# A change to a kernel

A Trainium2 kernel in raw Bass. Each change is traced through the code before it is run; then its result is given, and at the end why.

## The inputs

From the reference program:

~~~python
D_MODEL = 1024
BATCH = 1
SEQ = 4096
DEPTH = 2
N_A_LAYERS = DEPTH // 2
N_B_LAYERS = DEPTH - N_A_LAYERS
POOL_WINDOWS = (2, 4, 8, 16)
N_POOL_GROUPS = len(POOL_WINDOWS)
POOL_GROUP = D_MODEL // N_POOL_GROUPS
MAX_POOL = max(POOL_WINDOWS)
HEAD_DIM = 64
N_Q_HEADS = D_MODEL // HEAD_DIM
N_KV_HEADS = 4
Q_PER_KV = N_Q_HEADS // N_KV_HEADS
WINDOW = 128
BLOCK = 128
ROPE_THETA = 10000.0
N_GROUPS = 4
EXPERTS_PER_GROUP = 8
N_EXPERTS = N_GROUPS * EXPERTS_PER_GROUP
TOP_K_IN_GROUP = 2
D_EXPERT = 512
PLE_DIM = 256
EPS = 1e-6
kernel_name = 'yoco_pool_swa_sink_hier_moe_ple'
_drawn_inputs = setup_inputs
def setup_inputs(seed: int = 0) -> dict:
    key = jax.random.key(seed)
    ks = jax.random.split(key, 32)
    f32 = jnp.float32
    def nrm(k, shape, scale):
        return jax.random.normal(k, shape, f32) * scale
    D = D_MODEL
    QD = N_Q_HEADS * HEAD_DIM
    KD = N_KV_HEADS * HEAD_DIM
    positions = (jnp.arange(SEQ, dtype=jnp.int32)[None, :]
                 + jax.random.randint(ks[2], (BATCH, 1), 0, 1024, dtype=jnp.int32))
    return {
        'x': nrm(ks[0], (BATCH, SEQ, D), 1.0),
        'p': nrm(ks[1], (DEPTH, BATCH, SEQ, PLE_DIM), 1.0),
        'positions': positions,
        'g_mix': 1.0 + nrm(ks[3], (DEPTH, D), 0.05),
        'g_ffn': 1.0 + nrm(ks[4], (DEPTH, D), 0.05),
        'pool_w': nrm(ks[5], (N_A_LAYERS, N_POOL_GROUPS, POOL_GROUP, POOL_GROUP), POOL_GROUP ** -0.5),
        'pool_scale': 1.0 + nrm(ks[6], (N_A_LAYERS, D), 0.1),
        'g_kv': 1.0 + nrm(ks[7], (D,), 0.05),
        'w_k': nrm(ks[8], (D, KD), D ** -0.5),
        'w_v': nrm(ks[9], (D, KD), D ** -0.5),
        'w_q': nrm(ks[10], (N_B_LAYERS, D, QD), D ** -0.5),
        'w_o': nrm(ks[11], (N_B_LAYERS, QD, D), QD ** -0.5),
        'sinks': nrm(ks[12], (N_B_LAYERS, N_Q_HEADS), 0.5),
        'w_group_router': nrm(ks[13], (DEPTH, D, N_GROUPS), D ** -0.5),
        'b_group_router': nrm(ks[14], (DEPTH, N_GROUPS), 0.01),
        'w_expert_router': nrm(ks[15], (DEPTH, D, N_EXPERTS), D ** -0.5),
        'b_expert_router': nrm(ks[16], (DEPTH, N_EXPERTS), 0.01),
        'w_exp_gate': nrm(ks[17], (DEPTH, N_EXPERTS, D, D_EXPERT), D ** -0.5),
        'w_exp_up': nrm(ks[18], (DEPTH, N_EXPERTS, D, D_EXPERT), D ** -0.5),
        'w_exp_down': nrm(ks[19], (DEPTH, N_EXPERTS, D_EXPERT, D), D_EXPERT ** -0.5),
        'g_ple': 1.0 + nrm(ks[20], (DEPTH, D), 0.05),
        'w_ple_gate': nrm(ks[21], (DEPTH, D, D), D ** -0.5),
        'w_ple_up': nrm(ks[22], (DEPTH, PLE_DIM, D), 0.5 * PLE_DIM ** -0.5),
        'g_final': 1.0 + nrm(ks[23], (D,), 0.05),
    }
def setup_inputs(seed=0):
    import zlib
    import numpy as np
    out = dict(_drawn_inputs(seed))
    spreads = {}
    factors = {'g_kv': 4.008,
     'sinks': 24.594,
     'b_group_router': 3.15,
     'b_expert_router': 2.951,
     'g_ple': 5.188}
    for name, (base, spread) in spreads.items():
        noise = np.random.default_rng([zlib.crc32(name.encode()), seed]).standard_normal(out[name].shape)
        drawn = base * np.exp(spread * noise) if base else spread * noise
        out[name] = __import__('jax').numpy.asarray(drawn.astype(out[name].dtype))
    for name, factor in factors.items():
        out[name] = (out[name] * factor).astype(out[name].dtype)
    return out
~~~

## The kernel

This version passes the check below. Parts that the changes do not touch are left out, as marked.

~~~python
from contextlib import ExitStack
import numpy as np
import concourse.bass as bass
from concourse import mybir
F32 = mybir.dt.float32
BF16 = mybir.dt.bfloat16
I32 = mybir.dt.int32
U32 = mybir.dt.uint32
ALU = mybir.AluOpType
ACT = mybir.ActivationFunctionType
AX_X = mybir.AxisListType.X
P = 128
D = 1024
T = 4096
NT = T // P
KD = D // P
WINDOWS = (2, 4, 8, 16)
POOL_GROUP = D // len(WINDOWS)
TAIL = max(WINDOWS)
HEAD = 64
NQ = 16
NKV = 4
KVW = NKV * HEAD
NGRP = 4
EPG = 8
NE = NGRP * EPG
NLOG = NGRP + NE
F = 512
KF = F // P
PLE = 256
KPLE = PLE // P
EPS = 1e-6
NEG = -1.0e30
# ... lines 34 to 40 stand in the diff
        return
    eng.wait_ge(sem, value)
class Mem:
    def __init__(self, nc, tag, stack):
        self.nc, self.tag, self.stack = nc, tag, stack
        stack.enter_context(nc.cleanup_on_exit())
    def sb(self, name, shape, dt=F32):
        return self.stack.enter_context(self.nc.sbuf_tensor(f"{self.tag}_{name}", shape, dt))
    def ps(self, name, shape, dt=F32):
        return self.stack.enter_context(self.nc.psum_tensor(f"{self.tag}_ps_{name}", shape, dt))
    def sem(self, name):
        return self.nc.alloc_semaphore(f"{self.tag}_{name}")
    def sems(self, names):
        return [self.sem(n) for n in names.split()]
def row(vec):
    n = vec.shape[0]
    return vec.rearrange("(o n) -> o n", o=1).to_broadcast([P, n])
def mm3(pe, out, lhs_hi, lhs_lo, rhs_hi, rhs_lo, first, last):
    pe.matmul(out, lhs_hi, rhs_hi, start=first, stop=False)
    pe.matmul(out, lhs_hi, rhs_lo, start=False, stop=False)
    return pe.matmul(out, lhs_lo, rhs_hi, start=False, stop=last)
def constants_phase(nc, C):
    with ExitStack() as stack:
        m = Mem(nc, "cst", stack)
        keep = m.sb("keep", [P, 4, P])
        count = m.sb("count", [P, P])
        inv_count = m.sb("inv_count", [P, 4, P])
        filled, masked, band_ready = m.sems("filled masked band_ready")
        block = stack.enter_context(nc.Block())
        @block.gpsimd
        def _(pool):
            pool.memset(C.ident[:], 0.0).then_inc(filled, 1)
# ... lines 73 to 109 left out
        def _(dve):
            dve.wait_ge(masked, 17)
            dve.tensor_copy(C.ident_bf[:], C.ident[:]).then_inc(band_ready, 1)
# ... lines 113 to 117 left out
            dve.tensor_tensor(inv_count[:], inv_count[:], keep[:], ALU.mult).then_inc(band_ready, 1)
            dve.wait_ge(band_ready, 7)
            for g, w in enumerate(WINDOWS):
                dve.scalar_tensor_tensor(out=C.band[:, g, :], in0=keep[:, g, :], scalar=1.0 / w, in1=C.ident[:],
                                         op0=ALU.mult, op1=ALU.subtract).then_inc(band_ready, 1)
                dve.tensor_tensor(C.band_first[:, g, :], inv_count[:, g, :], C.ident[:],
                                  ALU.subtract).then_inc(band_ready, 1)
def load_router(nc, sp, A, m_wr, m_bias, layer, loaded):
    with nc.allow_non_contiguous_dma(reason="router columns, once"):
        sp.dma_start(m_wr[:, :, 0:NGRP],
                     A["w_group_router"][layer].rearrange("(k p) n -> p k n", p=P)).then_inc(loaded, 16)
        sp.dma_start(m_wr[:, :, NGRP:NLOG],
                     A["w_expert_router"][layer].rearrange("(k p) n -> p k n", p=P)).then_inc(loaded, 16)
        sp.dma_start(m_bias[:, 0:NGRP], row(A["b_group_router"][layer])).then_inc(loaded, 16)
        sp.dma_start(m_bias[:, NGRP:NLOG], row(A["b_expert_router"][layer])).then_inc(loaded, 16)
def pool_phase(nc, A, C):
    with ExitStack() as stack:
# ... lines 135 to 152 left out
        ps_pool = m.ps("pool", [P, KD, P])
        ps_mix = m.ps("mix", [P, D])
        ps_T = m.ps("T", [P, KD, P])
        ps_log = m.ps("log", [P, 512])
        loaded, folded, w_ready = m.sems("loaded folded w_ready")
        x_loaded, h1_stored, row_stored = ([m.sem(f"{n}{u}") for u in (0, 1)] for n in ("x_ld", "h1_st", "row_st"))
        ssx_done, msx_done, rsx_done, xn_done, pool_done, pooled_done, mix_done, h1_done = m.sems(
            "ssx_done msx_done rsx_done xn_done pool_done pooled_done mix_done h1_done")
        ssh_done, msh_done, rsh_done, hn_done, hi_done, lo_done, T_done, hnT_done, log_done, logits_done = m.sems(
            "ssh_done msh_done rsh_done hn_done hi_done lo_done T_done hnT_done log_done logits_done")
# ... lines 163 to 167 left out
        zeros_done, spare_filled = m.sems("zeros_done spare_filled")
        block = stack.enter_context(nc.Block())
        def steps(eng, step):
            step(0, 0, True, False)
            step(1, 1, True, True)
            with eng.Fori(1, NT // 2) as i:
# ... lines 174 to 177 left out
        def _(sp):
# ... lines 179 to 185 left out
            def step(t, u, mixer, router, more=True):
# ... lines 187 to 190 left out
                if router:
                    sp.wait_ge(lo_done, t)
                    sp.dma_start(row_t[t - 1], hrow[v][:]).then_inc(row_stored[v], 16)
                if mixer:
                    sp.wait_ge(h1_done, t + 1)
                    sp.dma_start(h1_t[t], h1[u][:]).then_inc(h1_stored[u], 16)
                    sp.dma_start(spare_t[t + (MAX_TILES + 1 - NT)], zeros[:]).then_inc(spare_filled, 16)
# ... lines 198 to 200 left out
            with sp.Fori(1, NT // 2 - 1) as i:
# ... lines 202 to 223 left out
        def _(act):
            def step(t, u, mixer, router):
# ... lines 226 to 229 left out
                if mixer:
# ... lines 231 to 235 left out
                    act.activation(xn[u][:], x[u][:], ACT.Copy, scale=rsx[:, u:u + 1]).then_inc(xn_done, 1)
                if router:
                    act.wait_ge(hn_done, t)
                    wait(act, row_stored[v], done(t - 3, v) if not isinstance(t, int) or t >= 3 else 0)
                    act.activation(hrow[v][:, 0:D], hn[v][:], ACT.Copy).then_inc(hi_done, 1)
                if mixer:
                    act.wait_ge(pool_done, t + 1)
                    wait(act, mix_done, t)
                    act.activation(pooled[:], ps_pool[:], ACT.Copy).then_inc(pooled_done, 1)
            steps(act, step)
        @block.vector
        def _(dve):
            dve.wait_ge(loaded, 16 * 8)
            for k in range(KD):
                g = k * P // POOL_GROUP
                dve.scalar_tensor_tensor(out=wpool[:, k, :], in0=wpool[:, k, :], scalar=g_mix[:, k:k + 1],
                                         in1=scale_row[:, g * POOL_GROUP:(g + 1) * POOL_GROUP],
                                         op0=ALU.mult, op1=ALU.mult).then_inc(w_ready, 1)
            def step(t, u, mixer, router):
                v = 1 - u
                if router:
                    dve.wait_ge(ssh_done, t)
                    dve.tensor_scalar(msh[:, v:v + 1], ssh[:, v:v + 1], 1.0 / D, EPS, ALU.mult, ALU.add).then_inc(msh_done, 1)
                if mixer:
                    dve.wait_ge(ssx_done, t + 1)
                    dve.tensor_scalar(msx[:, u:u + 1], ssx[:, u:u + 1], 1.0 / D, EPS, ALU.mult, ALU.add).then_inc(msx_done, 1)
                if router:
                    dve.wait_ge(rsh_done, t)
                    wait(dve, T_done, t - 2)
                    dve.scalar_tensor_tensor(out=hn[v][:], in0=h1[v][:], scalar=rsh[:, v:v + 1], in1=g_ffn[:],
                                             op0=ALU.mult, op1=ALU.mult).then_inc(hn_done, 1)
                    dve.wait_ge(hi_done, t)
                    dve.wait_ge(hn_done, t)
                    dve.tensor_tensor(hrow[v][:, D:2 * D], hn[v][:], hrow[v][:, 0:D], ALU.subtract).then_inc(lo_done, 1)
# ... lines 270 to 272 left out
                if mixer:
                    dve.wait_ge(mix_done, t + 1)
                    wait(dve, h1_stored[u], done(t - 2, u) if not isinstance(t, int) or t >= 2 else 0)
                    dve.tensor_tensor(h1[u][:], ps_mix[:], x[u][:], ALU.add).then_inc(h1_done, 1)
                if router:
                    dve.wait_ge(log_done, t)
                    dve.tensor_tensor(C.logits[:, bass.ds(t - 1, 1), :].rearrange("p a b -> p (a b)"), ps_log[:, 0:NLOG], bias[:],
# ... lines 280 to 282 left out
        def _(pe):
            pe.wait_ge(w_ready, KD)
            def step(t, u, mixer, router):
                v = 1 - u
                if mixer:
                    pe.wait_ge(xn_done, t + 1)
                    wait(pe, pooled_done, t)
                    first = isinstance(t, int) and t == 0
# ... lines 291 to 320 left out
def route_phase(nc, C, layer):
    with ExitStack() as stack:
        m = Mem(nc, f"rt{layer}", stack)
# ... lines 324 to 330 left out
        el = m.sb("el", [P, NT, NE])
# ... lines 332 to 336 left out
        one_hot = [m.sb(f"one_hot{c}", [P, NT, NE]) for c in (0, 1)]
        both = m.sb("both", [P, NT, NE])
        total = m.sb("total", [P, NT, NE])
        scan = [m.sb(f"scan{c}", [P, NT, NE]) for c in (0, 1)]
        tiles_i = m.sb("tiles_i", [P, NE], I32)
        tiles_f = [m.sb(f"tiles_f{c}", [P, NE]) for c in (0, 1, 2)]
        ends_f = m.sb("ends_f", [P, NE + 1])
# ... lines 344 to 351 left out
        is_hi = [m.sb(f"is_hi{c}", [P, B, MAX_TILES], BF16) for c in (0, 1)]
        token = [m.sb(f"token{c}", [P, B, 2, MAX_TILES], BF16) for c in (0, 1)]
        part = m.sb("part", [P, 2, MAX_TILES])
        ps_before = m.ps("before", [P, NT, NE])
        ps_total = m.ps("total", [P, NT, NE])
        ps_token = m.ps("token", [P, 512])
        s, e_in, e_out, ranked, summed, hot_done, token_done = m.sems(
            "dve_step exp_in exp_out ranked summed hot_done token_done")
# ... lines 360 to 367 left out
        def _(pe):
            pe.wait_ge(ranked, 1)
            for h in (0, 1):
                tt = slice(h * NT // 2, (h + 1) * NT // 2)
# ... lines 372 to 374 left out
            for b in range(2 * NT // B):
                pe.wait_ge(hot_done, b + 1)
                for j in range(B):
                    mm = pe.matmul(ps_token[:, 0:2 * MAX_TILES], is_lo[b % 2][:, j, :],
                                   token[b % 2][:, j, :, :].rearrange("p a b -> p (a b)"),
                                   start=b == 0 and j == 0, stop=b == 2 * NT // B - 1 and j == B - 1)
                mm.then_inc(token_done, 1)
        @block.vector
        def _(dve):
# ... lines 384 to 397 left out
            dve.tensor_tensor(ex[:], gl[:, :, 0:NGRP], gmax[:, :, 0:1].to_broadcast([P, NT, NGRP]),
                              ALU.subtract).then_inc(e_in, 1)
# ... lines 400 to 402 left out
            link(dve.tensor_scalar(pen[:], pen[:], -NEG, NEG, ALU.mult, ALU.add))
# ... lines 404 to 412 left out
            dve.tensor_tensor(ediff[:], emax[:, :, 1], emax[:, :, 0], ALU.subtract).then_inc(e_in, 1)
            for c in (0, 1):
                link(dve.tensor_copy(esel[:, c, :], eidx[:, :, c]))
                link(dve.tensor_tensor(one_hot[c][:], C.iota[:, 0:NE].unsqueeze(1).to_broadcast([P, NT, NE]),
                                       esel[:, c, :].unsqueeze(2).to_broadcast([P, NT, NE]), ALU.is_equal))
# ... lines 418 to 422 left out
            link(dve.tensor_tensor(den[:], den[:], esum[:], ALU.mult))
            link(dve.reciprocal(C.gates[:, 0, :], den[:]))
            link(dve.tensor_tensor(C.gates[:, 1, :], C.gates[:, 0, :], ediff[:], ALU.mult))
# ... lines 426 to 442 left out
            while step < NE:
                dve.tensor_copy(tiles_f[1 - b][:, 0:step], tiles_f[b][:, 0:step])
                link(dve.tensor_tensor(tiles_f[1 - b][:, step:NE], tiles_f[b][:, step:NE], tiles_f[b][:, 0:NE - step], ALU.add))
                b, step = 1 - b, 2 * step
            link(dve.memset(ends_f[:, 0:1], 0.0))
            link(dve.tensor_copy(ends_f[:, 1:NE + 1], tiles_f[b][:]))
            link(dve.tensor_copy(C.ends[:], ends_f[0:1, :]))
            link(dve.tensor_tensor(scan[a][:], scan[a][:], total[:], ALU.subtract))
            link(dve.tensor_tensor(scan[a][:], scan[a][:], ps_before[:], ALU.add))
            link(dve.scalar_tensor_tensor(out=scan[a][:], in0=ends_f[:, 0:NE].unsqueeze(1).to_broadcast([P, NT, NE]),
                                          scalar=float(P), in1=scan[a][:], op0=ALU.mult, op1=ALU.add))
            for c in (0, 1):
                link(dve.tensor_tensor(scan[1 - a][:], scan[a][:], one_hot[c][:], ALU.mult))
                link(dve.reduce_sum(slot_f[:, c, :], scan[1 - a][:], axis=AX_X))
            link(dve.tensor_copy(slot_i[:], slot_f[:]))
            link(dve.tensor_scalar(slot_f[:], slot_f[:], float(P), None, ALU.add))
            link(dve.tensor_copy(C.slot_row[:], slot_f[:]))
            flat = slot_i[:].rearrange("p c t -> p (c t)")
            link(dve.tensor_scalar(lo_i[:], flat, P - 1, None, ALU.bitwise_and))
            link(dve.tensor_scalar(hi_i[:], flat, 7, None, ALU.arith_shift_right))
            link(dve.tensor_copy(lo_f[:], lo_i[:]))
            link(dve.tensor_copy(hi_f[:], hi_i[:]))
            for b8 in range(2 * NT // B):
                w = b8 % 2
                cols = slice(b8 * B, (b8 + 1) * B)
                wait(dve, token_done, b8 - 1)
                t0 = b8 * B % NT
                dve.tensor_tensor(is_lo[w][:], C.iota[:].unsqueeze(1).to_broadcast([P, B, P]),
                                  lo_f[:, cols].unsqueeze(2).to_broadcast([P, B, P]), ALU.is_equal)
                link(dve.tensor_tensor(is_hi[w][:], C.iota[:, 0:MAX_TILES].unsqueeze(1).to_broadcast([P, B, MAX_TILES]),
                                       hi_f[:, cols].unsqueeze(2).to_broadcast([P, B, MAX_TILES]), ALU.is_equal))
                dve.tensor_scalar(token[w][:, :, 0, :], is_hi[w][:], C.lane[:, 0:1], None, ALU.mult)
                link(dve.tensor_tensor(token[w][:, :, 1, :], is_hi[w][:],
                                       C.iota[:, t0:t0 + B].unsqueeze(2).to_broadcast([P, B, MAX_TILES]), ALU.mult))
                dve.sem_inc(hot_done, 1)
            dve.wait_ge(token_done, 2 * NT // B)
            link(dve.tensor_copy(part[:].rearrange("p a b -> p (a b)"), ps_token[:, 0:2 * MAX_TILES]))
            link(dve.scalar_tensor_tensor(out=part[:, 0, :], in0=part[:, 1, :], scalar=float(P), in1=part[:, 0, :],
                                          op0=ALU.mult, op1=ALU.add))
            link(dve.tensor_copy(C.slot_token[:], part[:, 0, :]))
# ... lines 483 to 489 stand in the diff
        xrow = m.sb("xrow", [P, 2 * D], BF16)
        xT = m.sb("xT", [P, 2, KD, P], BF16)
        silu = m.sb("silu", [P, F])
        a32 = m.sb("a32", [P, F])
        a = m.sb("a", [P, 2, F], BF16)
# ... lines 495 to 509 stand in the diff
        block = stack.enter_context(nc.Block())
# ... lines 511 to 542 stand in the diff
                with act.Fori(first, end) as k:
                    act.wait_ge(gate_mm, k + 1)
# ... lines 545 to 567 stand in the diff
                pool.sem_inc(token_seen, 1)
                pool.indirect_dma_start(xrow[:], None, C.hn_rows, bass.IndirectOffsetOnAxis(ap=token[:, 0:1], axis=0)).then_inc(gathered, 16)
            def tiles(e):
                first, end = bounds(pool, e)
                with pool.Fori(first, end) as k:
                    pool.wait_ge(xT_mm, k + 1)
                    gather(k + 1)
# ... lines 575 to 611 stand in the diff
                pe.wait_ge(gathered, 16 * k + 16)
                for h in (0, 1):
# ... lines 614 to 645 stand in the diff
def split_weights(nc, C, tag, gains, jobs):
    depth = 4
    with ExitStack() as stack:
        m = Mem(nc, tag, stack)
        width = max(job[2].shape[1] for job in jobs)
        raw = [m.sb(f"raw{i}", [P, width]) for i in range(depth)]
        raw_loaded = [m.sem(f"raw_loaded{i}") for i in range(depth)]
        gain_loaded, gain_done, hi_done, lo_done = m.sems("gain_loaded gain_done hi_done lo_done")
        block = stack.enter_context(nc.Block())
        @block.sync
        def _(sp):
            with nc.allow_non_contiguous_dma(reason="one gain per partition, once"):
                for vec, _, gain in gains:
                    sp.dma_start(gain, vec.rearrange("(k p) -> p k", p=P)).then_inc(gain_loaded, 16)
            for n, (sources, _, hi, _) in enumerate(jobs):
                wait(sp, lo_done, n - depth + 1)
                for parts, rows in sources:
                    sp.dma_start(raw[n % depth][parts, 0:hi.shape[1]], rows).then_inc(raw_loaded[n % depth], 16)
        loads = [0] * depth
        landed = []
        for n, (sources, _, _, _) in enumerate(jobs):
            loads[n % depth] += 16 * len(sources)
            landed.append(loads[n % depth])
        @block.scalar
        def _(act):
            wait(act, gain_done, len(gains))
            for n, (_, gain, hi, _) in enumerate(jobs):
                act.wait_ge(raw_loaded[n % depth], landed[n])
                act.activation(hi, raw[n % depth][:, 0:hi.shape[1]], ACT.Copy,
                               scale=1.0 if gain is None else gain).then_inc(hi_done, 1)
        @block.vector
        def _(dve):
            wait(dve, gain_loaded, 16 * len(gains))
            for _, factor, gain in gains:
                dve.tensor_scalar(gain, gain, factor, None, ALU.mult).then_inc(gain_done, 1)
            wait(dve, gain_done, len(gains))
            for n, (_, gain, hi, lo) in enumerate(jobs):
                dve.wait_ge(hi_done, n + 1)
                src = raw[n % depth][:, 0:hi.shape[1]]
                dve.scalar_tensor_tensor(out=lo, in0=src, scalar=1.0 if gain is None else gain, in1=hi,
                                         op0=ALU.mult, op1=ALU.subtract).then_inc(lo_done, 1)
def rotary_tables(nc, A, C, cos, sin):
# ... lines 688 to 696 left out
    with ExitStack() as stack:
# ... lines 698 to 702 left out
        loaded, step_done, ready = m.sems("loaded step_done ready")
# ... lines 704 to 714 left out
        def _(dve):
# ... lines 716 to 724 left out
            shape = [P, NT, nf]
            link(dve.tensor_tensor(sin[:], pos[:].unsqueeze(2).to_broadcast(shape), inv[:].unsqueeze(1).to_broadcast(shape), ALU.mult))
            link(dve.tensor_scalar(turns[:], sin[:], 1.0 / two_pi, magic, ALU.mult, ALU.add))
            link(dve.tensor_scalar(turns[:], turns[:], -magic, None, ALU.add))
            for c in (c1, c2, c3):
                link(dve.scalar_tensor_tensor(out=sin[:], in0=turns[:], scalar=-c, in1=sin[:], op0=ALU.mult, op1=ALU.add))
            link(dve.tensor_scalar(turns[:], sin[:], float(np.pi / 2), -two_pi, ALU.is_gt, ALU.mult))
# ... lines 732 to 734 left out
def done(t, u):
    return 16 * ((t - u) // 2 + 1) if isinstance(t, int) else t * 8 + (16 - 8 * u)
def combine_phase(nc, A, C, layer, out):
    qkv = layer == 0
    with ExitStack() as stack:
        m = Mem(nc, f"cb{layer}", stack)
# ... lines 741 to 743 left out
        gains = [(A["g_ple"][layer], 1.0, g_ple[:])]
        rows = lambda w, k: [(slice(0, P), w[k * P:(k + 1) * P, :])]
        jobs = [(rows(A["w_ple_gate"][layer], k), g_ple[:, k:k + 1], wg[:, 0, k, :], wg[:, 1, k, :]) for k in range(KD)]
        jobs += [(rows(A["w_ple_up"][layer], k), None, wu[:, 0, k, :], wu[:, 1, k, :]) for k in range(KPLE)]
# ... lines 748 to 760 left out
        split_weights(nc, C, f"cw{layer}", gains, jobs)
# ... lines 762 to 770 left out
        xT = [m.sb(f"xT{u}", [P, 2, KD, P], BF16) for u in (0, 1)]
# ... lines 772 to 786 left out
        ps_x = m.ps("x", [P, 2, KD, P], BF16)
        ps_p = m.ps("p", [P, 2, KPLE, P], BF16)
        ps = [m.ps(f"b{i}", [P, 512]) for i in range(5)]
        ps_gate, ps_up = (ps[0], ps[2]), (ps[1], ps[3])
        ps_q, ps_kv = (ps[4], ps[0]), ps[1]
        g_loaded = m.sem("g_loaded")
        h_ld, p_ld, y_ld, h3_st, o_st = ([m.sem(f"{n}{u}") for u in (0, 1)] for n in ("h_ld", "p_ld", "y_ld", "h3_st", "o_st"))
        slot_done, slot_seen, part_done, h2_done, ss2_done, ms2_done, rs2_done = m.sems("slot_done slot_seen part_done h2_done ss2_done ms2_done rs2_done")
        xh_done, xl_done, ph_done, pl_done, x_mm, xT_done, pT_done = m.sems("xh_done xl_done ph_done pl_done x_mm xT_done pT_done")
        gate_mm, up_mm, th_done, mid_done, h3_done = m.sems("gate_mm up_mm th_done mid_done h3_done")
        ss3_done, ms3_done, rs3_done, x3h_done, x3l_done, x3_mm, x3T_done = m.sems("ss3_done ms3_done rs3_done x3h_done x3l_done x3_mm x3T_done")
        q_mm, kv_mm, v_done, rot_mul, rot_add, o_done, q_st = m.sems("q_mm kv_mm v_done rot_mul rot_add o_done q_st")
        h_t = C.h_mid.rearrange("(t p) d -> t p d", p=P)
        p_t = A["p"][layer].rearrange("b (t p) d -> (b t) p d", p=P)
# ... lines 801 to 805 left out
        def steps(eng, step):
# ... lines 807 to 810 left out
            with eng.Fori(1, NT // 2 - 1) as i:
# ... lines 812 to 817 left out
        def _(sp):
            if not qkv:
                sp.dma_start(g_final[:], row(A["g_final"])).then_inc(g_loaded, 16)
            def step(s, u, load, head, mid_, tail):
                if load:
# ... lines 823 to 849 left out
        def _(pool):
            def step(s, u, load, head, mid_, tail):
                if load:
                    t = s + 2
                    wait(pool, h2_done, t - 1)
                    at = slice(t, t + 1) if isinstance(t, int) else bass.ds(t, 1)
# ... lines 856 to 858 left out
                    for c, y in enumerate((y0, y1)):
                        pool.indirect_dma_start(y[u][:], None, C.y_rows,
                                                bass.IndirectOffsetOnAxis(ap=slot[u][:, c:c + 1], axis=0)).then_inc(y_ld[u], 16)
# ... lines 862 to 871 left out
        def _(act):
            def step(s, u, load, head, mid_, tail):
# ... lines 874 to 880 left out
                if head:
# ... lines 882 to 884 left out
                    act.activation(ph[:, 0, :], p_in[v][:], ACT.Copy).then_inc(ph_done, 1)
# ... lines 886 to 889 left out
                if tail and qkv:
# ... lines 891 to 893 left out
                    act.activation(x3[:, 0, :], h3[v][:], ACT.Copy, scale=rs3[:, 0:1]).then_inc(x3h_done, 1)
                if head:
                    t = s + 1
                    act.wait_ge(rs2_done, t + 1)
                    act.activation(x[:, 0, :], h2[v][:], ACT.Copy, scale=rs2[:, 0:1]).then_inc(xh_done, 1)
                if mid_:
                    for h in (0, 1):
                        act.wait_ge(gate_mm, 2 * s + h + 1)
                        wait(act, mid_done, 2 * s + h - 1)
                        act.activation(th[:, h, :], ps_gate[h][:], ACT.Tanh, scale=0.5).then_inc(th_done, 1)
            steps(act, step)
        @block.vector
        def _(dve):
            if not qkv:
                dve.wait_ge(g_loaded, 16)
            def rotate(t, at, src, dst, heads, n, mm, mm_count, pairs):
                nf = HEAD // 2
                shape = [P, heads, nf]
# ... lines 912 to 916 left out
                dve.tensor_tensor(ra[:, 0:w].rearrange("p (h f) -> p h f", f=nf), src.rearrange("p (h f) -> p h f", f=nf),
                                  c.to_broadcast([P, 2 * heads, nf]), ALU.mult)
                s4 = src.rearrange("p (h two f) -> p h two f", two=2, f=nf)
                a4 = ra[:, 0:w].rearrange("p (h two f) -> p h two f", two=2, f=nf)
                b4 = rb[:, 0:w].rearrange("p (h two f) -> p h two f", two=2, f=nf)
                dve.tensor_tensor(b4[:, :, 0, :], s4[:, :, 1, :], sn.to_broadcast(shape), ALU.mult)
                dve.tensor_tensor(b4[:, :, 1, :], s4[:, :, 0, :], sn.to_broadcast(shape), ALU.mult).then_inc(rot_mul, 1)
                dve.wait_ge(rot_mul, 3 * t + n + 1)
                for half, op in ((0, ALU.subtract), (1, ALU.add)):
# ... lines 926 to 931 left out
                    last = dve.tensor_tensor(o, i0, i1, op)
                last.then_inc(rot_add, 1)
            def step(s, u, load, head, mid_, tail):
                v = 1 - u
                if tail:
                    t = s - 1
                    dve.wait_ge(ss3_done, t + 1)
                    dve.tensor_scalar(ms3[:], ss3[:], 1.0 / D, EPS, ALU.mult, ALU.add).then_inc(ms3_done, 1)
                if head:
# ... lines 941 to 944 left out
                    dve.scalar_tensor_tensor(out=h2[v][:], in0=y0[v][:], scalar=C.gates[:, 0, at], in1=hin[v][:],
                                             op0=ALU.mult, op1=ALU.add).then_inc(part_done, 1)
                    dve.wait_ge(part_done, t + 1)
                    dve.scalar_tensor_tensor(out=h2[v][:], in0=y1[v][:], scalar=C.gates[:, 1, at], in1=h2[v][:],
                                             op0=ALU.mult, op1=ALU.add).then_inc(h2_done, 1)
                    dve.wait_ge(ph_done, t + 1)
                    dve.tensor_tensor(ph[:, 1, :], p_in[v][:], ph[:, 0, :], ALU.subtract).then_inc(pl_done, 1)
                    dve.wait_ge(ss2_done, t + 1)
                    dve.tensor_scalar(ms2[:], ss2[:], 1.0 / D, EPS, ALU.mult, ALU.add).then_inc(ms2_done, 1)
                if tail and qkv:
                    t = s - 1
                    dve.wait_ge(x3h_done, t + 1)
                    dve.scalar_tensor_tensor(out=x3[:, 1, :], in0=h3[v][:], scalar=rs3[:, 0:1], in1=x3[:, 0, :],
                                             op0=ALU.mult, op1=ALU.subtract).then_inc(x3l_done, 1)
# ... lines 959 to 961 left out
                if tail and not qkv:
                    t = s - 1
                    dve.wait_ge(rs3_done, t + 1)
                    wait(dve, o_st[v], done(t - 2, v) if not isinstance(t, int) or t >= 2 else 0)
                    dve.scalar_tensor_tensor(out=o_out[v][:], in0=h3[v][:], scalar=rs3[:, 0:1], in1=g_final[:],
                                             op0=ALU.mult, op1=ALU.mult).then_inc(o_done, 1)
                if head:
                    t = s + 1
                    dve.wait_ge(xh_done, t + 1)
                    dve.scalar_tensor_tensor(out=x[:, 1, :], in0=h2[v][:], scalar=rs2[:, 0:1], in1=x[:, 0, :],
                                             op0=ALU.mult, op1=ALU.subtract).then_inc(xl_done, 1)
                def residual(h):
                    c = slice(512 * h, 512 * h + 512)
                    dve.wait_ge(th_done, 2 * s + h + 1)
                    dve.wait_ge(up_mm, 2 * s + h + 1)
                    wait(dve, h3_done, 2 * s + h - 1)
                    dve.scalar_tensor_tensor(out=mid[:, h, :], in0=th[:, h, :], scalar=1.0, in1=ps_up[h][:],
                                             op0=ALU.add, op1=ALU.mult).then_inc(mid_done, 1)
                    dve.wait_ge(mid_done, 2 * s + h + 1)
                    dve.scalar_tensor_tensor(out=h3[u][:, c], in0=mid[:, h, :], scalar=0.5, in1=h2[u][:, c],
                                             op0=ALU.mult, op1=ALU.add).then_inc(h3_done, 1)
                if mid_:
                    if qkv:
                        wait(dve, h3_st[u], done(s - 2, u) if not isinstance(s, int) or s >= 2 else 0)
                    residual(0)
                if head:
# ... lines 988 to 990 left out
                    dve.tensor_copy(xT[v][:], ps_x[:]).then_inc(xT_done, 1)
# ... lines 992 to 1003 left out
        def _(pe):
# ... lines 1005 to 1008 left out
            def step(s, u, load, head, mid_, tail):
                v = 1 - u
                if tail and qkv:
                    t = s - 1
                    pe.wait_ge(x3l_done, t + 1)
                    if mid_:
                        pe.wait_ge(xT_done, s + 1)
# ... lines 1016 to 1019 left out
                def gate_up(h):
# ... lines 1021 to 1024 left out
                    product(ps_gate[h][:], xT[u], wg, KD, c).then_inc(gate_mm, 1)
# ... lines 1026 to 1029 left out
                    product(ps_up[h][:], pT[u], wu, KPLE, c).then_inc(up_mm, 1)
                if mid_:
                    pe.wait_ge(xT_done, s + 1)
                    pe.wait_ge(pT_done, s + 1)
                    gate_up(0)
                if head:
# ... lines 1036 to 1038 left out
                    wait(pe, xT_done, t)
# ... lines 1040 to 1051 left out
                if tail and qkv:
# ... lines 1053 to 1055 left out
                    product(ps_q[0][:], x3T, wq, KD, slice(0, 512)).then_inc(q_mm, 1)
                    if mid_:
                        pe.wait_ge(th_done, 2 * s + 1)
                    product(ps_q[1][:], x3T, wq, KD, slice(512, 1024)).then_inc(q_mm, 1)
                    if mid_:
                        pe.wait_ge(mid_done, 2 * s + 1)
                    product(ps_kv[:], x3T, wkv, KD, slice(0, 512)).then_inc(kv_mm, 1)
            steps(pe, step)
def attention_phase(nc, A, C):
    NP = NQ // 2
    with ExitStack() as stack:
        m = Mem(nc, "att", stack)
        wo = m.sb("wo", [P, 2, KD, D], BF16)
        src = A["w_o"][0].rearrange("(jj s i e) n -> jj i s e n", jj=2, s=2, i=4)
# ... lines 1070 to 1100 left out
        loaded, fixed = m.sems("loaded fixed")
        q_ld, kv_ld, h3_ld, h4_st, row_st = ([m.sem(f"{n}{u}") for u in (0, 1)] for n in ("q_ld", "kv_ld", "h3_ld", "h4_st", "row_st"))
        turn_mm, qT_done, kT_done, v_done, mask_done = m.sems("turn_mm qT_done kT_done v_done mask_done")
        s_mm, top_open, mx_done, nmx_done, e_done, pT_mm, pT_done, pv_mm = m.sems("s_mm top_open mx_done nmx_done e_done pT_mm pT_done pv_mm")
        diff_done, esink_done, den_done, rden_done, o_done, oh_done, ol_done, oT_mm, oT_done = m.sems(
            "diff_done esink_done den_done rden_done o_done oh_done ol_done oT_mm oT_done")
        wo_mm, h4_done, ss_done, ms_done, rs_done, hn_done, hi_done, lo_done, hnT_mm, hnT_done, log_mm, log_done = m.sems(
# ... lines 1108 to 1125 left out
        def _(sp):
# ... lines 1127 to 1133 left out
            def step(s, u, load, attend, tail):
# ... lines 1135 to 1150 left out
                if tail:
                    t = s - 1
                    sp.wait_ge(lo_done, t + 1)
# ... lines 1154 to 1170 left out
        def _(act):
            def step(s, u, load, attend, tail):
                v = 1 - u
                if attend:
                    act.wait_ge(turn_mm, s + 1)
                    wait(act, s_mm, NP * s)
                    act.activation(qT[:], ps_s[:].rearrange("p a b c -> p (a b c)"), ACT.Copy).then_inc(qT_done, 1)
# ... lines 1178 to 1190 left out
                def tail_hi():
                    t = s - 1
                    act.wait_ge(hn_done, t + 1)
                    wait(act, row_st[v], done(t - 2, v) if not isinstance(t, int) or t >= 2 else 0)
                    act.activation(hrow[v][:, 0:D], hn[:], ACT.Copy).then_inc(hi_done, 1)
# ... lines 1196 to 1205 left out
                if tail:
# ... lines 1207 to 1209 left out
                    act.activation(hnT[:], ps_x[:], ACT.Copy).then_inc(hnT_done, 1)
                if attend:
# ... lines 1212 to 1215 left out
                    act.activation(o[:, 0, :], o32[:], ACT.Copy).then_inc(oh_done, 1)
            steps(act, step)
        @block.vector
        def _(dve):
            dve.wait_ge(loaded, 16 * 9)
            def step(s, u, load, attend, tail):
# ... lines 1222 to 1242 left out
                def top(c):
# ... lines 1244 to 1255 left out
                    dve.tensor_scalar(nmx[:, 2 * c:2 * c + 2], mx[:, 2 * c:2 * c + 2], -1.0, None, ALU.mult).then_inc(nmx_done, 1)
                def turned(c):
# ... lines 1258 to 1260 left out
                def tail_part(n):
                    t = s - 1
                    if n == 0:
                        dve.wait_ge(wo_mm, t + 1)
                        dve.wait_ge(h3_ld[v], done(t, v))
                        wait(dve, h4_st[v], done(t - 2, v) if not isinstance(t, int) or t >= 2 else 0)
                        dve.tensor_tensor(h4[v][:], ps_x[:], h3[v][:], ALU.add).then_inc(h4_done, 1)
                    if n == 1:
                        dve.wait_ge(ss_done, t + 1)
                        dve.tensor_scalar(ms[:], ss[:], 1.0 / D, EPS, ALU.mult, ALU.add).then_inc(ms_done, 1)
                    if n == 2:
                        dve.wait_ge(rs_done, t + 1)
                        wait(dve, hnT_mm, t)
                        dve.scalar_tensor_tensor(out=hn[:], in0=h4[v][:], scalar=rs[:, 0:1], in1=g_ffn[:],
                                                 op0=ALU.mult, op1=ALU.mult).then_inc(hn_done, 1)
                    if n == 3:
                        dve.wait_ge(hi_done, t + 1)
                        dve.wait_ge(hn_done, t + 1)
                        dve.tensor_tensor(hrow[v][:, D:2 * D], hn[:], hrow[v][:, 0:D], ALU.subtract).then_inc(lo_done, 1)
# ... lines 1280 to 1298 left out
                if attend:
# ... lines 1300 to 1306 left out
                    dve.tensor_tensor(o32[:].rearrange("p (n e) -> p n e", e=HEAD), ps_o[:],
                                      den[:].unsqueeze(2).to_broadcast([P, NQ, HEAD]), ALU.mult).then_inc(o_done, 1)
                    dve.wait_ge(oh_done, s + 1)
                    dve.wait_ge(o_done, s + 1)
                    dve.tensor_tensor(o[:, 1, :], o32[:], o[:, 0, :], ALU.subtract).then_inc(ol_done, 1)
# ... lines 1312 to 1403 left out
        self.ident_bf = m.sb("ident_bf", [P, P], BF16)
        self.before = m.sb("before", [P, P])
# ... lines 1406 to 1419 left out
        self.ends = m.sb("ends", [1, NE + 1], I32)
# ... lines 1421 to 1429 left out
        C = Shared(nc, stack)
# ... lines 1431 to 1440 left out
def kernel(**inputs):
# ... lines 1442 to 1445 left out
    for name in _INS:
        arrays[f"in_{name}"] = a = np.ascontiguousarray(inputs[name])
        A[name] = nc.dram_tensor(f"in_{name}", a.shape, mybir.dt.from_np(a.dtype), kind="ExternalInput").ap()
# ... lines 1449 to 1452 left out
~~~

## The check

Each version is built for the chip and then run in the instruction-level simulator with its race detector on. The run must end, and the outputs must be finite and agree with the reference within bounds. A version can fail by a data race, a semaphore race, a deadlock, NaN or inf, wrong values, a read of memory that it has not written, or a refusal by the build. The simulator fills memory that was never written with NaN and refuses most reads of bytes that still belong to an earlier tile.

## Change 1, to the kernel above

~~~diff
--- before.py
+++ after.py
@@ -34,7 +34,7 @@
 MAX_TILES = 2 * NT + NE
 WCHUNK = 2048
 NCHUNK = 3 * D * F // P // WCHUNK
-RAW = 3
+POOL_CHUNKS = 4
 INV_FREQ = (np.float32(10000.0) ** (-np.arange(0, HEAD, 2, dtype=np.float32) / np.float32(HEAD))).astype(np.float32)
 def wait(eng, sem, value):
     if isinstance(value, int) and value <= 0:
@@ -483,7 +483,7 @@
 def experts_phase(nc, A, C, layer):
     with ExitStack() as stack:
         m = Mem(nc, f"ex{layer}", stack)
-        raw = m.sb("raw", [P, RAW, WCHUNK])
+        raw = m.sb("raw", [P, NCHUNK, WCHUNK])
         w_hi = [m.sb(f"w_hi{u}", [P, NCHUNK * WCHUNK], BF16) for u in (0, 1)]
         w_lo = [m.sb(f"w_lo{u}", [P, NCHUNK * WCHUNK], BF16) for u in (0, 1)]
         token = m.sb("token", [P, 1], I32)
@@ -495,15 +495,17 @@
         aT = m.sb("aT", [P, 2, KF, P], BF16)
         y = m.sb("y", [P, D])
         ps_gate = m.ps("gate", [P, F])
-        ps_up = m.ps("up", [P, F])
+        ps_up = [m.ps(f"up{h}", [P, 512]) for h in (0, 1)]
         ps_xT = m.ps("xT", [P, 2, KD, P], BF16)
-        ps_aT = m.ps("aT", [P, 2, KF, P], BF16)
+        turned = "p (h k n) -> p h k n"
+        ps_aT = [m.ps("aT", [P, 2, KF // 2, P], BF16)[:],
+                 ps_up[0][:, F // 2:512].bitcast(BF16).rearrange(turned, h=2, k=KF // 2)]
         ps_y = m.ps("y", [P, D])
-        raw_loaded = [m.sem(f"raw_loaded{i}") for i in range(RAW)]
-        hi_done, lo_done, token_done, gathered, xT_mm, xT_done = m.sems("hi_done lo_done token_done gathered xT_mm xT_done")
-        gate_mm, silu_done, up_mm, a32_done, a_hi_done, a_done = m.sems("gate_mm silu_done up_mm a32_done a_hi_done a_done")
+        raw_loaded = [m.sem(f"raw_loaded{c}") for c in range(NCHUNK)]
+        hi_done, pool_lo, dve_lo, token_done, token_seen, gathered, xT_mm, xT_done = m.sems(
+            "hi_done pool_lo dve_lo token_done token_seen gathered xT_mm xT_done")
+        gate_mm, silu_done, up_mm, a_mul, a_done = m.sems("gate_mm silu_done up_mm a_mul a_done")
         aT_mm, aT_done, down_mm, y_done, y_stored, last_stored = m.sems("aT_mm aT_done down_mm y_done y_stored last_stored")
-        token_seen = m.sem("token_seen")
         halves = "l e (h k p) n -> (l e h) p k n"
         src = [A[n].rearrange(halves, p=P, k=WCHUNK // w) for n, w in (("w_exp_gate", F), ("w_exp_up", F), ("w_exp_down", D))]
         y_t = C.y_rows.rearrange("(t p) d -> t p d", p=P)
@@ -511,32 +513,39 @@
         def bounds(eng, e):
             return (eng.value_load(C.ends[0:1, bass.ds(e, 1)], min_val=0, max_val=MAX_TILES - 2),
                     eng.value_load(C.ends[0:1, bass.ds(e + 1, 1)], min_val=1, max_val=MAX_TILES - 1))
+        def wait_split(eng, e, c):
+            if c < POOL_CHUNKS:
+                eng.wait_ge(pool_lo, POOL_CHUNKS * e + c + 1)
+            else:
+                eng.wait_ge(dve_lo, (NCHUNK - POOL_CHUNKS) * e + c - POOL_CHUNKS + 1)
+        def lo_part(eng, e, u, c, lo_done):
+            eng.wait_ge(hi_done, NCHUNK * e + c + 1)
+            w = slice(c * WCHUNK, (c + 1) * WCHUNK)
+            eng.tensor_tensor(w_lo[u][:, w], raw[:, c, :], w_hi[u][:, w], ALU.subtract).then_inc(lo_done, 1)
         @block.sync
         def _(sp):
             def load(e, c):
                 part, half = divmod(c, 2)
-                s = src[part]
-                ap = s[layer * 2 * NE + 2 * e + half]
-                sp.dma_start(raw[:, c % RAW, :].rearrange("p (k n) -> p k n", k=ap.shape[1]), ap).then_inc(raw_loaded[c % RAW], 16)
-            for c in range(RAW):
+                ap = src[part][layer * 2 * NE + 2 * e + half]
+                sp.dma_start(raw[:, c, :].rearrange("p (k n) -> p k n", k=ap.shape[1]), ap).then_inc(raw_loaded[c], 16)
+            for c in range(NCHUNK):
                 load(0, c)
             with sp.Fori(0, NE - 1) as e:
-                for c in range(RAW, RAW + NCHUNK):
-                    sp.wait_ge(lo_done, NCHUNK * e + c - RAW + 1)
-                    load(e + c // NCHUNK, c % NCHUNK)
-            for c in range(RAW, NCHUNK):
-                sp.wait_ge(lo_done, NCHUNK * (NE - 1) + c - RAW + 1)
-                load(NE - 1, c)
+                for c in range(NCHUNK):
+                    wait_split(sp, e, c)
+                    load(e + 1, c)
         @block.scalar
         def _(act):
-            def split(e, u, ends):
+            def split(e, u):
+                if not isinstance(e, int):
+                    ends = act.value_load(C.ends[0:1, bass.ds(e - 1, 1)], min_val=1, max_val=MAX_TILES - 1)
                 for c in range(NCHUNK):
-                    act.wait_ge(raw_loaded[c % RAW], 16 * (NCHUNK // RAW * e + c // RAW + 1))
-                    if ends is not None:
-                        act.wait_ge((gate_mm, up_mm, down_mm)[c // 2], ends)
-                    act.activation(w_hi[u][:, c * WCHUNK:(c + 1) * WCHUNK], raw[:, c % RAW, :], ACT.Copy).then_inc(hi_done, 1)
+                    act.wait_ge(raw_loaded[c], 16 * (e + 1))
+                    if not isinstance(e, int):
+                        act.wait_ge((gate_mm, up_mm, down_mm)[c // 2], ends * (1, 2, 2)[c // 2])
+                    act.activation(w_hi[u][:, c * WCHUNK:(c + 1) * WCHUNK], raw[:, c, :], ACT.Copy).then_inc(hi_done, 1)
             def store(k, stored):
-                act.wait_ge(y_done, k + 2)
+                act.wait_ge(y_done, 2 * k + 4)
                 act.dma_start(y_t[k + 1], y[:]).then_inc(stored, 16)
             def tiles(e):
                 first, end = bounds(act, e)
@@ -545,23 +554,21 @@
                     act.activation(silu[:], ps_gate[:], ACT.Silu).then_inc(silu_done, 1)
                     store(k - 1, y_stored)
                 return end
-            split(0, 0, None)
-            split(1, 1, None)
+            split(0, 0)
+            split(1, 1)
+            tiles(0)
             with act.Fori(0, NE // 2 - 1) as i:
                 for u in (0, 1):
-                    end = tiles(2 * i + u)
-                    split(2 * i + u + 2, u, end)
-            for e in (NE - 2, NE - 1):
-                end = tiles(e)
+                    split(2 * i + u + 2, u)
+                    tiles(2 * i + u + 1)
+            end = tiles(NE - 1)
             store(end - 1, last_stored)
             act.wait_ge(last_stored, 16)
         @block.gpsimd
         def _(pool):
             def split(e, u):
-                for c in range(NCHUNK):
-                    pool.wait_ge(hi_done, NCHUNK * e + c + 1)
-                    w = slice(c * WCHUNK, (c + 1) * WCHUNK)
-                    pool.tensor_tensor(w_lo[u][:, w], raw[:, c % RAW, :], w_hi[u][:, w], ALU.subtract).then_inc(lo_done, 1)
+                for c in range(POOL_CHUNKS):
+                    lo_part(pool, e, u, c, pool_lo)
             def gather(k):
                 pool.tensor_copy(token[:], C.slot_token[:, bass.ds(k, 1)]).then_inc(token_done, 1)
                 pool.wait_ge(token_done, k + 1)
@@ -575,37 +582,51 @@
             gather(0)
             split(0, 0)
             split(1, 1)
+            tiles(0)
             with pool.Fori(0, NE // 2 - 1) as i:
                 for u in (0, 1):
-                    tiles(2 * i + u)
                     split(2 * i + u + 2, u)
-            for e in (NE - 2, NE - 1):
-                tiles(e)
+                    tiles(2 * i + u + 1)
+            tiles(NE - 1)
         @block.vector
         def _(dve):
+            def split(e, u):
+                for c in range(POOL_CHUNKS, NCHUNK):
+                    lo_part(dve, e, u, c, dve_lo)
             def take_x(k):
                 dve.wait_ge(xT_mm, k + 1)
                 dve.tensor_copy(xT[:], ps_xT[:]).then_inc(xT_done, 1)
-            dve.memset(y[:], 0.0).then_inc(y_done, 1)
-            take_x(0)
             def tiles(e):
                 first, end = bounds(dve, e)
                 with dve.Fori(first, end) as k:
                     dve.wait_ge(silu_done, k + 1)
-                    dve.wait_ge(up_mm, k + 1)
-                    dve.tensor_tensor(a[:, 0, :], silu[:], ps_up[:], ALU.mult).then_inc(a_hi_done, 1)
-                    dve.tensor_tensor(a32[:], silu[:], ps_up[:], ALU.mult).then_inc(a32_done, 1)
-                    dve.wait_ge(a_hi_done, k + 1)
-                    dve.wait_ge(a32_done, k + 1)
-                    dve.tensor_tensor(a[:, 1, :], a32[:], a[:, 0, :], ALU.subtract).then_inc(a_done, 1)
-                    dve.wait_ge(aT_mm, k + 1)
-                    dve.tensor_copy(aT[:], ps_aT[:]).then_inc(aT_done, 1)
+                    for h in (0, 1):
+                        c = slice(h * F // 2, (h + 1) * F // 2)
+                        dve.wait_ge(up_mm, 2 * k + h + 1)
+                        dve.tensor_tensor(a[:, 0, c], silu[:, c], ps_up[h][:, 0:F // 2], ALU.mult)
+                        dve.tensor_tensor(a32[:, c], silu[:, c], ps_up[h][:, 0:F // 2], ALU.mult).then_inc(a_mul, 1)
+                        dve.wait_ge(a_mul, 2 * k + h + 1)
+                        dve.tensor_tensor(a[:, 1, c], a32[:, c], a[:, 0, c], ALU.subtract).then_inc(a_done, 1)
+                    for h in (0, 1):
+                        j = slice(h * KF // 2, (h + 1) * KF // 2)
+                        dve.wait_ge(aT_mm, 2 * k + h + 1)
+                        dve.tensor_copy(aT[:, :, j, :], ps_aT[h]).then_inc(aT_done, 1)
                     take_x(k + 1)
-                    dve.wait_ge(down_mm, k + 1)
                     dve.wait_ge(y_stored, 16 * k + 16)
-                    dve.tensor_copy(y[:], ps_y[:]).then_inc(y_done, 1)
-            with dve.Fori(0, NE) as e:
-                tiles(e)
+                    for n in (0, 1):
+                        dve.wait_ge(down_mm, 2 * k + n + 1)
+                        c = slice(512 * n, 512 * n + 512)
+                        dve.tensor_copy(y[:, c], ps_y[:, c]).then_inc(y_done, 1)
+            dve.memset(y[:], 0.0).then_inc(y_done, 2)
+            take_x(0)
+            split(0, 0)
+            split(1, 1)
+            tiles(0)
+            with dve.Fori(0, NE // 2 - 1) as i:
+                for u in (0, 1):
+                    split(2 * i + u + 2, u)
+                    tiles(2 * i + u + 1)
+            tiles(NE - 1)
         @block.tensor
         def _(pe):
             def turn_x(k):
@@ -614,32 +635,42 @@
                     for j in range(KD):
                         mm = pe.transpose(ps_xT[:, h, j, :], xrow[:, h * D + j * P:h * D + (j + 1) * P], C.ident_bf[:])
                 mm.then_inc(xT_mm, 1)
+            def turn_a(k, h):
+                pe.wait_ge(a_done, 2 * k + h + 1)
+                for part in (0, 1):
+                    for i in range(KF // 2):
+                        j = h * KF // 2 + i
+                        mm = pe.transpose(ps_aT[h][:, part, i, :], a[:, part, j * P:(j + 1) * P], C.ident_bf[:])
+                mm.then_inc(aT_mm, 1)
+            def into_f(ps, u, part, c):
+                for j in range(KD):
+                    w = slice((part * KD + j) * F + c.start, (part * KD + j) * F + c.stop)
+                    mm = mm3(pe, ps, xT[:, 0, j, :], xT[:, 1, j, :], w_hi[u][:, w], w_lo[u][:, w], j == 0, j == KD - 1)
+                return mm
             turn_x(0)
             def tiles(e, u):
                 first, end = bounds(pe, e)
                 with pe.Fori(first, end) as k:
                     pe.wait_ge(xT_done, k + 1)
-                    for part, ps, mm_done in ((0, ps_gate, gate_mm), (1, ps_up, up_mm)):
-                        pe.wait_ge(lo_done, NCHUNK * e + 2 * part + 2)
-                        for j in range(KD):
-                            w = slice((part * KD + j) * F, (part * KD + j + 1) * F)
-                            mm = mm3(pe, ps[:], xT[:, 0, j, :], xT[:, 1, j, :], w_hi[u][:, w], w_lo[u][:, w], j == 0, j == KD - 1)
-                        mm.then_inc(mm_done, 1)
+                    wait_split(pe, e, 1)
+                    into_f(ps_gate[:], u, 0, slice(0, F)).then_inc(gate_mm, 1)
+                    wait_split(pe, e, 3)
+                    for h in (0, 1):
+                        into_f(ps_up[h][:, 0:F // 2], u, 1, slice(h * F // 2, (h + 1) * F // 2)).then_inc(up_mm, 1)
+                    turn_a(k, 0)
                     turn_x(k + 1)
-                    pe.wait_ge(a_done, k + 1)
+                    turn_a(k, 1)
+                    wait_split(pe, e, NCHUNK - 1)
+                    pe.wait_ge(y_done, 2 * k + 2)
                     for h in (0, 1):
-                        for j in range(KF):
-                            mm = pe.transpose(ps_aT[:, h, j, :], a[:, h, j * P:(j + 1) * P], C.ident_bf[:])
-                    mm.then_inc(aT_mm, 1)
-                    pe.wait_ge(lo_done, NCHUNK * e + NCHUNK)
-                    pe.wait_ge(aT_done, k + 1)
-                    pe.wait_ge(y_done, k + 1)
-                    for n in (0, 1):
-                        for j in range(KF):
-                            w = slice(2 * KD * F + j * D + n * 512, 2 * KD * F + j * D + (n + 1) * 512)
-                            mm = mm3(pe, ps_y[:, n * 512:(n + 1) * 512], aT[:, 0, j, :], aT[:, 1, j, :], w_hi[u][:, w],
-                                     w_lo[u][:, w], j == 0, j == KF - 1)
-                    mm.then_inc(down_mm, 1)
+                        pe.wait_ge(aT_done, 2 * k + h + 1)
+                        for n in (0, 1):
+                            for j in range(h * KF // 2, (h + 1) * KF // 2):
+                                w = slice(2 * KD * F + j * D + n * 512, 2 * KD * F + j * D + (n + 1) * 512)
+                                mm = mm3(pe, ps_y[:, n * 512:(n + 1) * 512], aT[:, 0, j, :], aT[:, 1, j, :], w_hi[u][:, w],
+                                         w_lo[u][:, w], j == 0, j == KF - 1)
+                            if h == 1:
+                                mm.then_inc(down_mm, 1)
             with pe.Fori(0, NE // 2) as i:
                 for u in (0, 1):
                     tiles(2 * i + u, u)
~~~

### Trace

1. The diff, hunk by hunk.
- `RAW = 3` goes and `POOL_CHUNKS = 4` arrives.
- `raw` grows to `[P, NCHUNK, WCHUNK]`.
- `ps_up` becomes two `[P, 512]` tensors. `ps_aT` becomes a half-size tensor plus a bf16 view of `ps_up[0][:, F // 2:512]`.
- Semaphores: `raw_loaded` per chunk; `pool_lo`, `dve_lo` and `a_mul` are new; `lo_done`, `a_hi_done` and `a32_done` go.
- `wait_split` and `lo_part` are new helpers, and the SP loads are re-looped.
- ACT: `split` reads `ends` itself, and `store` counts by two.
- Pool splits chunks 0-3 and DVE splits 4-5; the loops are rotated by one expert.
- DVE tiles work in halves of F, of KF and of `y`.
- PE: `up`, `turn_a` and the down product go in halves.

2. Sizes. NCHUNK = 3·1024·512/128/2048 = 6. `raw` is 6·2048·4 = 49152 bytes, up by 24576. `w_hi` and `w_lo` take 49152 each, and the small tiles about 20 KiB, so the phase takes about 164 KiB per partition. The shared tensors are partly left out. Those printed are a few KiB each, against about 208 KiB usable, so no shortage shows.

3. PSUM banks. gate 1, up0 1, up1 1, xT 4096 bytes = 2, aT 2·2·128·2 = 1024 bytes, y 2. Does a 1024-byte aT push `ps_y` off a bank boundary, so that a 512-column product crosses banks? The passing combine phase has `ps_p` of 2·2·128·2 = 1024 bytes followed by five `[P, 512]` tensors, each taking full 512-column products. Those only work bank-aligned, so small tensors are rounded up to a bank. The total is 8 banks of 8, which fits.

4. The view. Columns 256..511 in fp32 are 1024 bytes, 512 bf16 elements; `"p (h k n) -> p h k n"` with h=2, k=2 gives n=128. `turn_a` writes `ps_aT[h][:, part, i, :]`, 128 wide, bf16 from bf16, at even aligned positions. The dtype and shape are right for a transpose.

5. Shared bank up0. Can a transpose into it clear an accumulation still open, or meet a DVE read of columns 0..255? `turn_a(k, 1)` waits `a_done` 2k+2. DVE gives that after both halves' multiplies, so after its reads of `ps_up[0]`; and PE has finished both up groups by then in issue order. The PSUM page of the Trainium skill says a 2-byte transpose clears the bank's bits and overwrites, leaving unnamed data alone; no later product continues the old group. `into_f` restarts with `j == 0` as start.

6. The other direction: next tile's up0 product against DVE's copy out of `ps_aT[1]`. PE itself waits `aT_done` 2k+2 in the down product of tile k, before tile k+1. So accesses of the bank alternate cleanly. DVE's read of `ps_aT[0]` during `turn_a(k, 1)` is in another bank, and its read of `ps_up[0]` while PE fills `ps_up[1]` likewise.

7. DVE tile, k=0. `silu_done` 1, then h=0: `up_mm` 1; two multiplies, the second incrementing `a_mul` to 1; wait 1; subtract, `a_done` 1. h=1: 2, 2, 2. The first multiply carries no increment: is its write of `a[:, 0, c]` covered by the wait on the second? VectorE is a strict FIFO, and the printed `tiles_f` code has an unmarked copy followed by a linked one, read next trip. The later instruction's completion covers the earlier. Each multiply has one PSUM operand, which is legal.

8. `aT`: copies of halves wait `aT_mm` 1 and 2. PE reads j 0..1 after `aT_done` 1 while DVE writes j 2..3; the bytes are disjoint. Tile k+1 overwrites `aT` only after DVE waited `down_mm` 2k+2. `a` is rewritten only after `aT_mm` 2k+2. `silu` is rewritten only after `gate_mm` k+2, which PE issues after `a_done` 2k+2; `ps_gate` is covered by the same wait.

9. `xT`: `take_x(k + 1)` waits `xT_mm` k+2, from `turn_x(k + 1)`, issued after both up products of tile k, the last readers of `xT`. Matmuls complete in order, per the TensorE page, so the overwrite is safe. `turn_x(k + 1)` writes `ps_xT` after PE waited `xT_done` k+1.

10. `y`: the memset gives 2. Tile 0: ACT `store(-1)` waits 2·(-1)+4 = 2, `y_stored` 16; PE waits 2; DVE waits `y_stored` 16, then `down_mm` 1 and 2, raising `y_done` to 4. Tile 5: store waits 12, which tile 4 left (2+2·5); PE also waits 12; DVE waits 96 on `y_stored`, met by six stores. The last `store(end - 1)` waits 2·end+2, what tile end-1 leaves. The memset's increment of 2: the Trainium skill speaks of compute increments by 1, without stating that 2 is refused; it remains a small question. Reads of `ps_y` half 0 during PE's half 1 are in different banks, and the `h == 0` partial sums of each half stay open in separate banks.

11. Weights. Expert 0: Pool gives `pool_lo` 1..4, DVE `dve_lo` 1..2. PE waits `pool_lo` 2, 4 and `dve_lo` 2: gate chunks 0-1, up 2-3, down 4-5. Expert 7: `pool_lo` 30, 32 and `dve_lo` 16. Expert 31: 126, 128, 64. SP with e=0..30 waits chunk c of e before loading e+1. Since `lo_part` waited `hi_done`, the ACT read is finished too. Each `raw_loaded[c]` has at most one DMA in flight and reaches 16(e+1), so no mixed completions can satisfy a wait.

12. Overwriting `w_hi[u]`. `split(2)` loads `C.ends[1]`, the end of expert 0. It waits `gate_mm` at ends and `up_mm` and `down_mm` at 2·ends; two increments per tile agree. `split(31)` loads `ends[30]`, the end of expert 29. The `w_lo` writers come after `hi_done`, so the PE readers are behind them.

13. Could the added DVE splits deadlock? The order everywhere is split 0, split 1, tiles 0, split 2, tiles 1, ..., split 31, tiles 30, tiles 31, with i 0..14. DVE at `split(2)` needs ACT's chunks 4-5, which need expert 0's down products, already awaited by DVE in its tile, and the raw of expert 2, which needs `dve_lo` of expert 1, given earlier. Beyond that ACT needs from DVE only `y_done` for the stores in its tiles, also given earlier. Pool's split likewise precedes `tiles(1)`; PE on expert 1 stalls for `gathered` until Pool moves on, while ACT's `split(2)` waits for products of expert 0 only. At the start, `take_x(0)` needs `gather(0)`, which precedes Pool's split. No cycle forms.

14. Operands: Pool touches SBUF only; `lo_part` inputs both start at partition 0. PE's `into_f` slices run to (part·8+j)·512+512 at most 8192, two up chunks included.

15. Weighing: no race, count error or cycle was found. The riskiest new access is the transpose into the spare half of up0's bank; `pe.wait_ge(a_done, 2 * k + h + 1)` closes it, with the later `aT_done` wait. Remaining doubt lies in the increment of 2 and unseen shared space. The forecast is a pass.

Verdict before the run: it passes the check (chance of passing: 88 in 100).

### Result

The version passed the check.

## Why change 1 passed

A near version failed with a data race:

~~~text
PsumBankConflict: PSUM bank conflict (core 0): PE WRITE(ex0_ps_aT) and the earlier DVE READ(ex0_ps_aT) both use PSUM bank 5, partitions 0-31, and nothing orders them: the earlier instruction is DVE instruction #491 and engine PE is only synchronized with DVE instructions through #490.
Prior Instruction I-1737 : DVE TensorCopy wait:S[ex0_aT_mm]>=R[DVE_tmp_1722] out=[dt.bfloat16@ex0_aT_set:[[1024, 128], [512, 2], [1, 256]]] in=[dt.bfloat16@ex0_ps_aT_set:[[1024, 128], [512, 2], [1, 256]]]  update:S[ex0_aT_done]++1
[cut]
~~~

From that version to this one (the hunks that bear on the fault; 2 others are left out):

~~~diff
--- before.py
+++ after.py
@@ -498,5 +498,7 @@
         ps_up = [m.ps(f"up{h}", [P, 512]) for h in (0, 1)]
         ps_xT = m.ps("xT", [P, 2, KD, P], BF16)
-        ps_aT = m.ps("aT", [P, 2, KF, P], BF16)
+        turned = "p (h k n) -> p h k n"
+        ps_aT = [m.ps("aT", [P, 2, KF // 2, P], BF16)[:],
+                 ps_up[0][:, F // 2:512].bitcast(BF16).rearrange(turned, h=2, k=KF // 2)]
         ps_y = m.ps("y", [P, D])
         raw_loaded = [m.sem(f"raw_loaded{c}") for c in range(NCHUNK)]
@@ -606,5 +611,5 @@
                         j = slice(h * KF // 2, (h + 1) * KF // 2)
                         dve.wait_ge(aT_mm, 2 * k + h + 1)
-                        dve.tensor_copy(aT[:, :, j, :], ps_aT[:, :, j, :]).then_inc(aT_done, 1)
+                        dve.tensor_copy(aT[:, :, j, :], ps_aT[h]).then_inc(aT_done, 1)
                     take_x(k + 1)
                     dve.wait_ge(y_stored, 16 * k + 16)
@@ -634,6 +639,7 @@
                 pe.wait_ge(a_done, 2 * k + h + 1)
                 for part in (0, 1):
-                    for j in range(h * KF // 2, (h + 1) * KF // 2):
-                        mm = pe.transpose(ps_aT[:, part, j, :], a[:, part, j * P:(j + 1) * P], C.ident_bf[:])
+                    for i in range(KF // 2):
+                        j = h * KF // 2 + i
+                        mm = pe.transpose(ps_aT[h][:, part, i, :], a[:, part, j * P:(j + 1) * P], C.ident_bf[:])
                 mm.then_inc(aT_mm, 1)
             def into_f(ps, u, part, c):
~~~

The most breakable place is the second half of `turn_a`: PE transposes half 1 while DVE may still be copying half 0. PSUM is ordered by bank, so disjoint columns in one bank do not help (skill page on PSUM).

In the near version both halves lay in one tensor, `[P, 2, KF, P]` BF16, 2048 bytes, one bank. After `aT_mm` reached 2k+1, DVE copied half 0 (the message's input pattern `[512, 2], [1, 256]`). PE's half 1 waited only on `a_done`, which DVE had raised before that copy. The message names exactly a PE write of `ex0_ps_aT` against that DVE read, bank 5, synchronized only through #490 while the read is #491. That the write is half 1's transpose is likely, not named.

Here `ps_aT[0]` has its own bank and half 1 lies in `ps_up[0][:, F // 2:512]`. The copy of half 0 therefore meets no PE write. The new sharing is ordered: `pe.wait_ge(a_done, 2 * k + h + 1)` with h=1 follows both multiplies that read `ps_up[0]`, and `pe.wait_ge(aT_done, 2 * k + h + 1)` with h=1 stands before the next tile's `into_f` into that bank.

On a chip. No chip run of this version is shown, and a pass in the simulator leaves that open.

The trace in hindsight. The forecast was right. Steps 5 and 6 decided it. They ordered PE's writes of the bank of `ps_up[0]` behind DVE's reads of it, and step 6 also noted that the read of `ps_aT[0]` during `turn_a(k, 1)` is in another bank, the very point on which the near version failed. The recounted semaphore values, bank total and loop order agree with the code. One remark in step 2 is false, without effect on the forecast: the shared tensors whose declarations are printed (`ident_bf`, `before`, `ends`) take 256, 512 and 132 bytes per partition, not a few KiB each. Step 2's finding that the space suffices rested partly on left-out shared tensors, and step 3's rounding to a bank was inferred from the passing combine phase; in the simulator the pass settles both, as well as the memset's increment of 2.

To carry over. When a PSUM tile is produced and copied out in halves so that the engines overlap, put the halves in different banks or order the second half's writes behind the first half's copy. If one half borrows spare columns of another tensor's bank, check that tensor's last read and next write against it.
